# A change to a kernel

A Trainium2 kernel in Tile for eight cores. Each change is traced through the code before it is run; then its result is given, and at the end why.

## The inputs

From the reference program:

~~~python
D_MODEL = 2048
BATCH = 1
SEQ = 256
DEPTH = 2
CTX_LEN = 256
GRID_W = 64
EPS = 1e-6
HEAD_DIM = 128
ATTN_W = 3 * D_MODEL // 4
N_Q_HEADS = ATTN_W // HEAD_DIM
N_KV_HEADS = 4
Q_GROUP = N_Q_HEADS // N_KV_HEADS
KV_W = N_KV_HEADS * HEAD_DIM
ROPE_THETA = 10000.0
Q_BLOCK = 128
POOL_WINDOWS = (2, 4, 8, 16)
POOL_W = D_MODEL // 4
POOL_GROUP = POOL_W // len(POOL_WINDOWS)
EVEN_IN = ATTN_W + 2 * KV_W + POOL_W
EVEN_MIX = ATTN_W + POOL_W
FFT_W = D_MODEL // 2
N_FFT_GROUPS = 4
FFT_GROUP = FFT_W // N_FFT_GROUPS
CONV_W = D_MODEL // 2
CONV_WIDTH = 3
ODD_IN = FFT_W + 3 * CONV_W
ODD_MIX = FFT_W + CONV_W
D_FF = -(-8 * D_MODEL // (3 * 256)) * 256
N_EVEN = (DEPTH + 1) // 2
N_ODD = DEPTH // 2
kernel_name = 'hybrid_attn_pool_fourier_conv_dit'
_drawn_inputs = setup_float32
def setup_float32(seed: int = 0) -> dict:
    key = jax.random.key(0)
    ks = jax.random.split(key, 24)
    nrm = jax.random.normal
    f32 = jnp.float32
    return {
        'x': nrm(ks[0], (BATCH, SEQ, D_MODEL), f32),
        'c': nrm(ks[1], (BATCH, D_MODEL), f32),
        'ctx': nrm(ks[2], (BATCH, CTX_LEN, D_MODEL), f32),
        'c_ctx': nrm(ks[3], (D_MODEL,), f32),
        'norm_g': 1.0 + 0.02 * nrm(ks[4], (DEPTH, 2, D_MODEL), f32),
        'w_mod': nrm(ks[5], (DEPTH, D_MODEL, 6 * D_MODEL), f32) * (0.5 * D_MODEL ** -0.5),
        'b_mod': 0.02 * nrm(ks[6], (DEPTH, 6 * D_MODEL), f32),
        'w_in_even': nrm(ks[7], (N_EVEN, D_MODEL, EVEN_IN), f32) * D_MODEL ** -0.5,
        'w_out_even': nrm(ks[8], (N_EVEN, EVEN_MIX, D_MODEL), f32) * EVEN_MIX ** -0.5,
        'q_norm_g': 1.0 + 0.02 * nrm(ks[9], (N_EVEN, HEAD_DIM), f32),
        'k_norm_g': 1.0 + 0.02 * nrm(ks[10], (N_EVEN, HEAD_DIM), f32),
        'w_pool': nrm(ks[11], (N_EVEN, len(POOL_WINDOWS), POOL_GROUP, POOL_GROUP), f32) * POOL_GROUP ** -0.5,
        'pool_scale': 1.0 + 0.02 * nrm(ks[12], (N_EVEN, POOL_W), f32),
        'w_in_odd': nrm(ks[13], (N_ODD, D_MODEL, ODD_IN), f32) * D_MODEL ** -0.5,
        'w_out_odd': nrm(ks[14], (N_ODD, ODD_MIX, D_MODEL), f32) * ODD_MIX ** -0.5,
        'conv_w': nrm(ks[15], (N_ODD, CONV_WIDTH, CONV_W), f32) * CONV_WIDTH ** -0.5,
        'w_ffn_gate': nrm(ks[16], (DEPTH, D_MODEL, D_FF), f32) * D_MODEL ** -0.5,
        'w_ffn_up': nrm(ks[17], (DEPTH, D_MODEL, D_FF), f32) * D_MODEL ** -0.5,
        'w_ffn_down': nrm(ks[18], (DEPTH, D_FF, D_MODEL), f32) * D_FF ** -0.5,
        'final_g': 1.0 + 0.02 * nrm(ks[19], (D_MODEL,), f32),
    }
def setup_float32(seed=0):
    import zlib
    import numpy as np
    out = dict(_drawn_inputs(seed))
    spreads = {}
    factors = {'ctx': 3.8,
     'norm_g': 4.27,
     'q_norm_g': 8.0,
     'k_norm_g': 8.0,
     'pool_scale': 8.0,
     'final_g': 2.908}
    for name, (base, spread) in spreads.items():
        noise = np.random.default_rng([zlib.crc32(name.encode()), seed]).standard_normal(out[name].shape)
        drawn = base * np.exp(spread * noise) if base else spread * noise
        out[name] = __import__('jax').numpy.asarray(drawn.astype(out[name].dtype))
    for name, factor in factors.items():
        out[name] = (out[name] * factor).astype(out[name].dtype)
    return out
def setup_inputs():
    return {k: jnp.asarray(v).astype(jnp.bfloat16) for k, v in setup_float32(0).items()}
~~~

## The kernel

This version passes the check below. Parts that the changes do not touch are left out, as marked.

~~~python
from contextlib import ExitStack
import ml_dtypes
import numpy as np
import concourse.bass as bass
from concourse import mybir
BF = mybir.dt.bfloat16
F32 = mybir.dt.float32
ALU = mybir.AluOpType
ACTF = mybir.ActivationFunctionType
AXX = mybir.AxisListType.X
AXES = ("core_a", "core_b", "hbm")
PAIRS = ("core_a", "core_b")
GROUP = [list(range(8))]
D = 2048
KC = 16
FF = 704
EPS = 1e-6
RING = 18
WINDOW = 900
MODW = 1408
def input_shard_spec():
    return {
        "c": (None, AXES),
        "c_ctx": (AXES,),
        "w_mod": (None, AXES, None),
        "w_out_even": (None, None, AXES),
        "w_out_odd": (None, None, AXES),
        "w_ffn_gate": (None, None, AXES),
        "w_ffn_up": (None, None, AXES),
        "w_ffn_down": (None, None, AXES),
        "conv_w": (None, None, AXES),
        "w_pool": (None, PAIRS, None, None),
        "pool_scale": (None, PAIRS),
        "final_g": (AXES,),
    }
# ... lines 36 to 42 left out
    rc = np.stack([cos, cos], axis=2).reshape(256, 128)
# ... lines 44 to 52 left out
        at = a.T
        for hf in range(2):
# ... lines 55 to 62 left out
    for hf in range(2):
# ... lines 64 to 70 left out
def kernel(tc, ins, outs):
    nc = tc.nc
    es = ExitStack()
    with es:
        es.enter_context(tc.manual_schedule(engines={mybir.EngineType.PE, mybir.EngineType.DVE, mybir.EngineType.Activation}))
        _body(tc, nc, ins, outs, es)
def _body(tc, nc, ins, outs, es):
    sb = es.enter_context(tc.tile_pool(name="sb", bufs=1))
    att_cm = tc.tile_pool(name="att", bufs=1)
    att = att_cm.__enter__()
    ps = es.enter_context(tc.tile_pool(name="ps", bufs=2, space=bass.MemoryType.PSUM))
# ... lines 82 to 86 left out
    t_id = nc.inline_tensor(id_np, name="t_id")
    V, S, P, T = nc.vector, nc.scalar, nc.gpsimd, nc.tensor
    spid = nc.sync.partition_id()
    sg, sh_ = spid // 2, spid % 2
    chain = []
    SYNC = mybir.DependencyInfo(mybir.DependencyClass.Sync, mybir.DependencyReason.DATA)
    def wdma(out, in_, kb):
        i = nc.sync.dma_start(out=out, in_=in_)
        tot = kb
        for prev, n in reversed(chain):
            if tot >= WINDOW:
                tc.add_manual_dep(i.ins, prev.ins.name, SYNC, reason="dma window")
                break
            tot += n
        chain.append((i, kb))
    nstream = [0]
    def exchange(out_ap, in_ap):
        nstream[0] += 1
        with tc.collective(replica_groups=GROUP, shared_outs=[out_ap], sems=1, stream=f"x{nstream[0] % 4}") as cc:
            (recv,) = cc.sems
            inc = cc.remote_dma_broadcast_einops(out_ap, in_ap, remote_sem=recv, repeat="R p f -> S p R f")
            cc.wait_inc(recv, inc, acquire=[out_ap])
    def bank():
        return ps.tile([128, 512], F32, tag="bank", bufs=6, name="bank")
    def sm():
        return ps.tile([128, 512], F32, tag="sm", bufs=2, name="sm")
    def smb():
        return ps.tile([128, 1024], BF, tag="sm", bufs=2, name="smb")
    cT = sb.tile([128, 2, 2], BF, name="cT")
    S.dma_start(out=cT[:, :, 0], in_=ins["c"][0].rearrange("(k p) -> p k", p=128))
    S.dma_start(out=cT[:, :, 1], in_=ins["c_ctx"][:].rearrange("(k p) -> p k", p=128))
    ident = sb.tile([128, 128], BF, name="ident")
    S.dma_start(out=ident[:], in_=t_id[:])
    scf = att.tile([128, 2, 2], F32, name="silu_f")
    sc = sb.tile([128, 2, 2, 2], BF, name="silu_c")
# ... lines 122 to 126 left out
    rows0 = att.tile([96, 128], BF, name="rows0")
    rows1 = att.tile([96, 128], BF, name="rows1")
    rows2 = att.tile([96, 128], BF, name="rows2")
    V.memset(rows2[64:96], 0.0)
    S.dma_start(out=rows0[:], in_=ins["b_mod"][0].rearrange("(j p) -> j p", p=128))
    S.dma_start(out=rows1[:], in_=ins["b_mod"][1].rearrange("(j p) -> j p", p=128))
    S.dma_start(out=rows2[0:64], in_=ins["norm_g"][:].rearrange("l i (j p) -> (l i j) p", p=128))
    S.dma_start(out=rows2[64:65], in_=ins["pool_scale"][:])
    S.dma_start(out=rows2[65:68], in_=ins["conv_w"][0])
    S.dma_start(out=rows2[68:70], in_=ins["final_g"][:].rearrange("(k p) -> k p", p=128))
    rope = att.tile([128, 2, 2, 128], F32, name="rope")
    gq = att.tile([128, 128], BF, name="gq")
    gk = att.tile([128, 128], BF, name="gk")
    pmat = att.tile([128, 2, 128], BF, name="pmat")
    wpool = att.tile([128, 128], BF, name="wpool")
    dct = sb.tile([128, 2, 256], BF, name="dct")
    cnt = sb.tile([128, 2, 2, 256], BF, name="cnt")
    ones = sb.tile([128, 128], BF, name="ones")
    V.memset(ones[:], 1.0)
    nhalf = sb.tile([128, 8], F32, name="nhalf")
    V.memset(nhalf[:], -0.5)
    ones32 = att.tile([128, 128], F32, name="ones32")
    P.memset(ones32[:], 1.0)
    def rstd_of(ssq, out, n):
        m = sb.tile([128, 8], F32, tag="rs_m", bufs=4, name="rs_m")
        w = out.shape[1]
        V.tensor_scalar(m[:, 0:w], ssq, 1.0 / n, EPS, ALU.mult, ALU.add)
        P.tensor_tensor(out, m[:, 0:w], nhalf[:, 0:w], ALU.pow)
    pieces = []
    def ring():
        return sb.tile([128, 2816], BF, tag="ring", bufs=RING, name="ring")
    def mod_cols(lo, hi):
        return [(c0, min(c0 + MODW, hi)) for c0 in range(lo, hi, MODW)]
    def plan_mod(layer, lo, hi):
        for c0, c1 in mod_cols(lo, hi):
            def f(c0=c0, c1=c1):
                t = ring()
                v = t[:, 0:2 * (c1 - c0)].rearrange("p (k c) -> p k c", k=2)
                for k in range(2):
                    wdma(v[:, k], ins["w_mod"][layer][k * 128:k * 128 + 128, c0:c1], (c1 - c0) // 4)
                return v
            pieces.append((("mod", layer, c0), f))
    def plan_out(name, layer):
        for h, (k0, k1) in enumerate(((0, 11), (11, 16))):
            def f(k0=k0, k1=k1):
                t = ring()
                v = t[:, 0:256 * (k1 - k0)].rearrange("p (k c) -> p k c", c=256)
                for a in range(k0, k1, 6):
                    b = min(a + 6, k1)
                    wdma(v[:, a - k0:b - k0], ins[name][0][a * 128:b * 128].rearrange("(k p) c -> p k c", p=128), 64 * (b - a))
                return v
            pieces.append((("out", layer, h), f))
    def w_out(layer, k, m):
        h = int(k >= 11)
        return get(("out", layer, h))[:, k - 11 * h, m * 128:(m + 1) * 128]
    def plan_gu(layer):
        for h in range(8):
            def f(h=h):
                t = ring()
                v = t[:].rearrange("p (k c) -> p k c", k=2)
                for i, nm in enumerate(("w_ffn_gate", "w_ffn_up")):
                    wdma(v[:, :, i * FF:(i + 1) * FF],
                         ins[nm][layer][h * 256:h * 256 + 256].rearrange("(k p) c -> p k c", p=128), 352)
                return v
            pieces.append((("gu", layer, h), f))
    def plan_dn(layer):
        for h in range(5):
            def f(h=h):
                t = ring()
                w = ins["w_ffn_down"][layer]
                if h < 4:
                    for i in range(2):
                        r = 2 * h + i
                        wdma(t[:, i * 1280:(i + 1) * 1280].rearrange("p (k c) -> p k c", k=5),
                             w[r * FF:r * FF + 640].rearrange("(k p) c -> p k c", p=128), 320)
                    wdma(t[0:64, 2560:2816], w[h * FF + 640:h * FF + FF], 32)
                else:
                    wdma(t[0:64, 0:1024].rearrange("p (r c) -> p r c", r=4),
                         w.rearrange("(r q) c -> q r c", q=FF)[640:FF, 4:8], 128)
                return t
            pieces.append((("dn", layer, h), f))
    def w_dn(layer, r, k, m):
        if k < 5:
            o = (r % 2) * 1280 + k * 256 + m * 128
            return get(("dn", layer, r // 2))[:, o:o + 128]
        if r < 4:
            return get(("dn", layer, r))[0:64, 2560 + m * 128:2688 + m * 128]
        o = (r - 4) * 256 + m * 128
        return get(("dn", layer, 4))[0:64, o:o + 128]
    loaded = {}
    nloaded = [0]
    def prefetch(upto):
        while nloaded[0] < min(upto, len(pieces)):
            k, f = pieces[nloaded[0]]
            loaded[k] = f()
            nloaded[0] += 1
    index = {}
    def get(key):
        prefetch(index[key] + 1)
        return loaded[key]
    def used(key):
        prefetch(index[key] + 1 + RING)
    xt = sb.tile([128, 4, D], BF, tag="xt", bufs=1, name="xt")
    def load_x():
        wdma(xt[:, 0:1], ins["x"][0][bass.ds(sh_ * 128, 128), :].rearrange("(o p) c -> p o c", o=1), 512)
        wdma(xt[:, 1:2], ins["x"][0][bass.ds((1 - sh_) * 128, 128), :].rearrange("(o p) c -> p o c", o=1), 512)
        wdma(xt[:, 2], ins["ctx"][0, 0:128], 512)
        wdma(xt[:, 3], ins["ctx"][0, 128:256], 512)
    win = sb.tile([128, KC, 768], BF, tag="win", bufs=1, name="win")
# ... lines 236 to 251 left out
    def load_win2():
        w2 = sb.tile([128, KC, 768], BF, tag="win", bufs=1, name="win2")
        win2[0] = w2
        for h in range(2):
            rows = ins["w_in_odd"][0][h * 1024:h * 1024 + 1024]
            dst = w2[:, h * 8:h * 8 + 8]
            for o, n, src in ((0, 256, sg * 256), (256, 128, spid * 128 + 1024), (384, 128, spid * 128 + 2048), (512, 128, spid * 128 + 3072)):
                wdma(dst[:, :, o:o + n], rows[:, bass.ds(src, n)].rearrange("(k p) c -> p k c", p=128), 512)
    def load_tabs():
        wdma(dct[:].rearrange("p (o k) f -> p o k f", o=1), t_dc[bass.ds(sh_, 1)].rearrange("o p k f -> p o k f"), 128)
        wdma(cnt[:], t_cn[:], 256)
    plan_mod(0, 0, 4096)
    pieces.append(("x", load_x))
    pieces.append(("win", load_win))
    plan_mod(0, 4096, 12288)
    plan_out("w_out_even", 0)
    plan_mod(1, 0, 4096)
    plan_gu(0)
    plan_dn(0)
    plan_mod(1, 4096, 12288)
    pieces.append(("win2", load_win2))
    pieces.append(("tabs", load_tabs))
    plan_out("w_out_odd", 1)
    plan_gu(1)
    plan_dn(1)
    for i, (k, f) in enumerate(pieces):
        index[k] = i
    class ModJob:
        def __init__(self, layer, lo, hi, w):
            self.layer, self.lo, self.hi, self.w = layer, lo, hi, w
            self.cols = mod_cols(lo, hi)
            self.acc = None
        def steps(self):
            w2 = 2 * self.w
            self.acc = sm()
            for c0, c1 in self.cols:
                v = get(("mod", self.layer, c0))
                for q in range((c1 - c0) // 128):
                    j = (c0 - self.lo) // 128 + q
                    for k in range(2):
                        T.matmul(self.acc[:, j * w2:(j + 1) * w2], v[:, k, q * 128:(q + 1) * 128],
                                 sc[:, k, 0:self.w].rearrange("p w e -> p (w e)"), start=(k == 0), stop=(k == 1))
                used(("mod", self.layer, c0))
            return self
        def send(self):
            n = (self.hi - self.lo) // 128 * self.w
            snd = sb.tile([128, n], F32, tag="mod_s", bufs=2, name="mod_s")
            V.tensor_reduce(snd[:], self.acc[:, 0:2 * n].rearrange("p (f e) -> p f e", e=2), AXX, ALU.add)
            self.rcv = sb.tile([128, 8, n], F32, tag="mod_r", bufs=2, name="mod_r")
            exchange(self.rcv[:], snd[:])
            return self
        def result(self):
            n = (self.hi - self.lo) // 128 * self.w
            m = sb.tile([128, n], F32, name=f"mod_{self.layer}_{self.lo}")
            V.tensor_reduce(m[:], self.rcv[:].rearrange("p r f -> p f r"), AXX, ALU.add)
            if self.w == 1:
                V.tensor_tensor(m[:], m[:], bT[self.layer][:, self.lo // 128:self.hi // 128], ALU.add)
            return m
# ... lines 310 to 312 left out
    pt = smb()
# ... lines 314 to 316 left out
    vecT = sb.tile([128, 288], F32, name="vecT")
# ... lines 318 to 321 left out
    cw = [vecT[:, 161 + j:162 + j] for j in range(3)]
    fg = [vecT[:, 164 + m:165 + m] for m in range(2)]
    ssx = att.tile([128, 6], F32, name="ssx")
    rsx = att.tile([128, 4], F32, name="rsx")
    junk = att.tile([128, D], BF, tag="j1", bufs=1, name="junk")
    junk2 = att.tile([128, 128], BF, name="junk2")
    hT = sb.tile([128, KC, 512], BF, tag="hT", bufs=1, name="hT")
    a0 = att.tile([128, 32, 2], F32, name="a0")
    kvc = [bank(), bank()]
    kvx = [bank(), bank()]
    qx = bank()[:, 0:384]
    def side_stats(s):
        c0 = 2 * s
        S.activation(junk[:], xt[:, c0], ACTF.Square, accum_out=ssx[:, c0:c0 + 1])
        jv = att.tile([128, D // 2], BF, tag="j2", bufs=1, name="jv")
        hi = xt[:, c0 + 1, 1024:2048]
        V.tensor_tensor_reduce(jv[:], hi, hi, 1.0, 0.0, ALU.mult, ALU.add, ssx[:, 4 + s:5 + s])
        S.activation(junk[:, 0:1024], xt[:, c0 + 1, 0:1024], ACTF.Square, accum_out=ssx[:, c0 + 1:c0 + 2])
        V.tensor_tensor(ssx[:, c0 + 1:c0 + 2], ssx[:, c0 + 1:c0 + 2], ssx[:, 4 + s:5 + s], ALU.add)
        rstd_of(ssx[:, 2 * s:2 * s + 2], rsx[:, 2 * s:2 * s + 2], D)
        return None
    def side_rb(s):
        dgx = att.tile([128, 2, 128], F32, tag="dgx", bufs=2, name="dgx")
        for i in range(2):
            V.tensor_scalar(dgx[:, i], ident[:], rsx[:, 2 * s + i:2 * s + i + 1], None, ALU.mult)
        pr = sm()
        T.matmul(pr[:, 0:256], ones32[:], dgx[:].rearrange("p i f -> p (i f)"), start=True, stop=True)
        rB = att.tile([128, 256], F32, tag="rB", bufs=2, name="rB")
        S.copy(rB[:], pr[:, 0:256])
        return rB
    nmod = [0]
    def side_h(s, rB, jp):
        pt = smb()
        for jj in range(2):
            for i in range(2):
                T.transpose(pt[:, (2 * jj + i) * 128:(2 * jj + i + 1) * 128], xt[:, 2 * s + i, (2 * jp + jj) * 128:(2 * jp + jj + 1) * 128], ident[:])
        hn = att.tile([128, 2, 256], F32, tag="hn", bufs=4, name="hn")
        V.tensor_tensor(hn[:], pt[:, 0:512].rearrange("p (j t) -> p j t", j=2), rB[:].unsqueeze(1).to_broadcast([128, 2, 256]), ALU.mult)
        for jj in range(2):
            j = 2 * jp + jj
            dst = hT[:, j, 256 * s:256 * s + 256]
            nmod[0] += 1
            if nmod[0] % 4:
                S.activation(dst, hn[:, jj], ACTF.Identity, bias=a0[:, j, s:s + 1], scale=a0[:, 16 + j, s:s + 1])
            else:
                V.tensor_scalar(dst, hn[:, jj], a0[:, 16 + j, s:s + 1], a0[:, j, s:s + 1], ALU.mult, ALU.add)
    def kv_x(j):
        st, sp = j == 0, j == KC - 1
        for i in range(2):
            T.matmul(kvx[i][:, 0:384], hT[:, j, i * 128:i * 128 + 128], win[:, j, 384:768], start=st, stop=sp)
    def kv_c(j):
        st, sp = j == 0, j == KC - 1
        for i in range(2):
            T.matmul(kvc[i][:, 0:256], hT[:, j, 256 + i * 128:384 + i * 128], win[:, j, 384:640], start=st, stop=sp)
    v4 = lambda ap: ap.rearrange("p (a b f) -> p a b f", a=2, b=2)
    with tc.manual_schedule(engines={mybir.EngineType.Pool}):
        side_stats(0)
        rB0 = side_rb(0)
        m00 = j00.result()
        m0v = m00[:].rearrange("p (j w) -> p j w", w=2)
        for w in range(2):
            V.tensor_tensor(a0[:, :, w], m0v[:, :, w], bT[0][:, 0:32], ALU.add)
            V.scalar_tensor_tensor(a0[:, 16:32, w], a0[:, 16:32, w], 1.0, gT(0, 0), ALU.add, ALU.mult)
        side_stats(1)
        for jp in range(8):
            side_h(0, rB0, jp)
            if jp:
                kv_x(2 * jp - 2)
                kv_x(2 * jp - 1)
            if jp == 3:
                rB1 = side_rb(1)
        cq = att.tile([128, 128], F32, name="cq")
        sq_ = att.tile([128, 2, 2, 32], F32, name="sq_")
        ck = att.tile([128, 2, 128], F32, name="ck")
        sk = att.tile([128, 2, 2, 2, 32], F32, name="sk")
        P.tensor_tensor(cq[:], rope[:, 0, 0], gq[:], ALU.mult)
        P.tensor_tensor(sq_[:, :, 0], v4(rope[:, 0, 1])[:, :, 0], v4(gq[:])[:, :, 1], ALU.mult)
        P.tensor_tensor(sq_[:, :, 1], v4(rope[:, 0, 1])[:, :, 1], v4(gq[:])[:, :, 0], ALU.mult)
        for h in range(2):
            P.tensor_tensor(ck[:, h], rope[:, h, 0], gk[:], ALU.mult)
            P.tensor_tensor(sk[:, h, :, 0], v4(rope[:, h, 1])[:, :, 0], v4(gk[:])[:, :, 1], ALU.mult)
            P.tensor_tensor(sk[:, h, :, 1], v4(rope[:, h, 1])[:, :, 1], v4(gk[:])[:, :, 0], ALU.mult)
    kv_x(14)
    kv_x(15)
    for jp in range(8):
        side_h(1, rB1, jp)
        if jp >= 1:
            kv_c(2 * jp - 2)
            kv_c(2 * jp - 1)
    kv_c(14)
    kv_c(15)
    for j in range(KC):
        T.matmul(qx, hT[:, j, 0:128], win[:, j, 0:384], start=(j == 0), stop=(j == KC - 1))
    prefetch(index["win"] + 1 + RING)
    ssk = att.tile([128, 7], F32, name="ssk")
    rsk = att.tile([128, 7], F32, name="rsk")
# ... lines 418 to 420 left out
    t1 = att.tile([128, 2, 128], F32, tag="hn", bufs=4, name="kt1")
    t2 = att.tile([128, 2, 2, 2, 32], F32, tag="hn", bufs=4, name="kt2")
    kn = att.tile([128, 4, 128], F32, tag="hn", bufs=4, name="kn")
    kh = att.tile([128, 2, 4, 128], BF, tag="hn", bufs=4, name="kh")
    for h in range(2):
        V.tensor_tensor(t1[:, h], kvx[h][:, 0:128], ck[:, h], ALU.mult)
        kv = v4(kvx[h][:, 0:128])
        for b in range(2):
            V.tensor_tensor(t2[:, h, :, b], kv[:, :, 1 - b], sk[:, h, :, b], ALU.mult)
    V.tensor_tensor(t1[:], t1[:], t2[:].rearrange("p h a b f -> p h (a b f)"), ALU.add)
    for h in range(2):
        V.tensor_scalar(kn[:, h], t1[:, h], rsk[:, h:h + 1], None, ALU.mult)
        V.scalar_tensor_tensor(kn[:, 2 + h], kvc[h][:, 0:128], rsk[:, 2 + h:3 + h], gk[:], ALU.mult, ALU.mult)
    vn = att.tile([128, 4, 128], BF, name="vn")
    un = att.tile([128, 2, 128], BF, name="un")
    S.copy(kh[:, 0], kn[:])
    for h in range(2):
        S.copy(un[:, h], kvx[h][:, 256:384])
        S.copy(vn[:, h], kvx[h][:, 128:256])
        S.copy(vn[:, 2 + h], kvc[h][:, 128:256])
    V.tensor_tensor(kh[:, 1], kn[:], kh[:, 0], ALU.subtract)
    kT = att.tile([128, 2, 4, 128], BF, tag="j2", bufs=1, name="kT")
    qT = att.tile([128, 2, 3, 128], BF, name="qT")
    ptk = smb()
    for e in range(2):
        for i in range(4):
            T.transpose(ptk[:, (4 * e + i) * 128:(4 * e + i + 1) * 128], kh[:, e, i], ident[:])
    qt1 = att.tile([128, 3, 128], F32, tag="dgx", bufs=2, name="qt1")
    qt2 = att.tile([128, 3, 128], F32, tag="dgx", bufs=2, name="qt2")
    qh = att.tile([128, 2, 3, 128], BF, name="qh")
    q3 = qx.rearrange("p (h f) -> p h f", h=3)
    q5 = qx.rearrange("p (h a b f) -> p h a b f", h=3, a=2, b=2)
    qt25 = qt2[:].rearrange("p h (a b f) -> p h a b f", a=2, b=2)
    V.tensor_tensor(qt1[:], q3, cq[:].unsqueeze(1).to_broadcast([128, 3, 128]), ALU.mult)
    for b in range(2):
        V.tensor_tensor(qt25[:, :, :, b], q5[:, :, :, 1 - b], sq_[:, :, b].unsqueeze(1).to_broadcast([128, 3, 2, 32]), ALU.mult)
    V.tensor_tensor(qt1[:], qt1[:], qt2[:], ALU.add)
    V.tensor_copy(qh[:, 0], qt1[:])
    V.tensor_tensor(qh[:, 1], qt1[:], qh[:, 0], ALU.subtract)
    S.copy(kT[:].rearrange("p e i f -> p (e i f)"), ptk[:])
    for h in range(3):
        S.activation(junk2[:], q3[:, h], ACTF.Square, accum_out=ssk[:, 4 + h:5 + h])
    rstd_of(ssk[:, 4:7], rsk[:, 4:7], 128)
    pp = sm()
    for h in range(2):
        T.matmul(pp[:, 0:128], un[:, h], pmat[:, h], start=(h == 0), stop=(h == 1))
    plT = att.tile([128, 128], BF, name="plT")
    S.copy(plT[:], pp[:, 0:128])
    pt = smb()
    for e in range(2):
        for i in range(3):
            T.transpose(pt[:, (3 * e + i) * 128:(3 * e + i + 1) * 128], qh[:, e, i], ident[:])
    V.tensor_copy(qT[:].rearrange("p e i f -> p (e i f)"), pt[:, 0:768])
    mx = att.tile([128, 3], F32, name="mx")
    qs = att.tile([128, 3], F32, name="qs")
    sums = att.tile([128, 3], F32, name="sums")
    rsum = att.tile([128, 3], F32, name="rsum")
    pm = att.tile([128, 3, 512], BF, tag="j1", bufs=1, name="pm")
    V.tensor_scalar(qs[:], rsk[:, 4:7], float(128 ** -0.5), None, ALU.mult)
    for h in range(3):
        so = bank()[:]
        for n_, (eq, ek) in enumerate(((0, 0), (0, 1), (1, 0))):
            T.matmul(so, qT[:, eq, h], kT[:, ek].rearrange("p i f -> p (i f)"), start=(n_ == 0), stop=(n_ == 2))
        V.reduce_max(mx[:, h:h + 1], so, axis=AXX)
        V.tensor_scalar(mx[:, h:h + 1], mx[:, h:h + 1], qs[:, h:h + 1], -1.0, ALU.mult, ALU.mult)
        S.activation(pm[:, h], so, ACTF.Exp, bias=mx[:, h:h + 1], scale=qs[:, h:h + 1], accum_out=sums[:, h:h + 1])
    mine = att.tile([128, 4, 128], BF, name="mine")
    mix0 = sb.tile([128, 2, 8, 256], BF, tag="xt", bufs=1, name="mix0")
    pp = sm()
    T.matmul(pp[:, 0:128], wpool[:], plT[:], start=True, stop=True)
    V.tensor_scalar(mine[:, 3], pp[:, 0:128], pscale, None, ALU.mult)
    xo = att.tile([128, 2, 256], BF, name="xo")
    V.tensor_copy(xo[:, 0:1], xt[:, bass.ds(vh, 1), bass.ds(vpid * 256, 256)])
    V.tensor_copy(xo[:, 1:2], xt[:, bass.ds(1 - vh, 1), bass.ds(vpid * 256, 256)])
    pT = att.tile([128, 3, 4, 128], BF, name="pT")
    def norm_p(h):
        V.reciprocal(rsum[:, h:h + 1], sums[:, h:h + 1])
        V.tensor_scalar(pm[:, h], pm[:, h], rsum[:, h:h + 1], None, ALU.mult)
        pt = smb()
        for k in range(4):
            T.transpose(pt[:, k * 128:(k + 1) * 128], pm[:, h, k * 128:(k + 1) * 128], ident[:])
        S.copy(pT[:, h].rearrange("p k f -> p (k f)"), pt[:, 0:512])
    def pv(h):
        ov = bank()
        for k in range(4):
            T.matmul(ov[:, 0:128], vn[:, k], pT[:, h, k], start=(k == 0), stop=(k == 3))
        V.tensor_copy(mine[:, h], ov[:, 0:128])
# ... lines 508 to 511 left out
    pv(1)
    exchange(mix0[:, 0], mine[:, 0:2].rearrange("p i f -> p (i f)"))
    pv(2)
    exchange(mix0[:, 1], mine[:, 2:4].rearrange("p i f -> p (i f)"))
    xres = sb.tile([128, 2, 256], F32, name="xres")
    pt = smb()
    for m in range(2):
        for h in range(2):
            T.transpose(pt[:, m * 256 + h * 128:m * 256 + h * 128 + 128], xo[:, h, m * 128:(m + 1) * 128], ident[:])
    V.tensor_copy(xres[:], pt[:, 0:512].rearrange("p (m t) -> p m t", m=2))
    j01 = ModJob(0, 4096, 12288, 1).steps().send()
    att_cm.__exit__(None, None, None)
    late = es.enter_context(tc.tile_pool(name="late", bufs=1, reuse_waits="tile"))
    def rest_of(layer, job):
        m = job.result()[:].rearrange("p (c j) -> p c j", c=4)
        o = sb.tile([128, 4, 2], F32, name=f"own{layer}")
        V.tensor_copy(o[:], m[:, :, bass.ds(vpid * 2, 2)])
        a = sb.tile([128, 16], F32, name=f"amp{layer}")
        V.scalar_tensor_tensor(a[:], m[:, 2], 1.0, gT(layer, 1), ALU.add, ALU.mult)
        return o[:, 0], m[:, 1], a[:], o[:, 3]
    class Gather:
        def __init__(self, hf, gate, psrc):
            tk = slice(hf * 128, hf * 128 + 128)
            self.snd = late.tile([128, 258], BF, tag="xs", bufs=2, name="xs")
            self.sq = late.tile([128, 2, 128], BF, tag="xsq", bufs=2, name="xsq")
            for m in range(2):
                V.scalar_tensor_tensor(xres[:, m, tk], psrc[:, m], gate[:, m:m + 1], xres[:, m, tk], ALU.mult, ALU.add)
            S.activation(self.sq[:], xres[:, :, tk], ACTF.Square)
            V.tensor_copy(self.snd[:, 0:256].rearrange("p (m t) -> p m t", m=2), xres[:, :, tk])
        def send(self):
            pq = sm()
            for m in range(2):
                T.matmul(pq[:, 0:1], self.sq[:, m], ones[:, 0:1], start=(m == 0), stop=(m == 1))
            V.tensor_copy(self.snd[:, 256:257], pq[:, 0:1])
            V.tensor_tensor(self.snd[:, 257:258], pq[:, 0:1], self.snd[:, 256:257], ALU.subtract)
            rcv = late.tile([128, 8, 258], BF, tag="xr", bufs=2, name="xr")
            exchange(rcv[:], self.snd[:])
            return rcv
    def norm_mod(rcv, a, sh):
        ss = late.tile([128, 1], F32, tag="ss", bufs=2, name="ss")
        rs = late.tile([128, 1], F32, tag="rs", bufs=2, name="rs")
        V.tensor_reduce(ss[:], rcv[:, :, 256:258], mybir.AxisListType.XY, ALU.add)
        rstd_of(ss[:], rs[:], D)
        dg = late.tile([128, 128], BF, tag="dg", bufs=2, name="dg")
        V.tensor_scalar(dg[:], ident[:], rs[:], None, ALU.mult)
        pr = sm()
        T.matmul(pr[:, 0:128], ones[:], dg[:], start=True, stop=True)
        rb = late.tile([128, 128], BF, tag="rb", bufs=2, name="rb")
        V.tensor_copy(rb[:], pr[:, 0:128])
        h = late.tile([128, 16, 128], BF, tag="hh", bufs=2, name="hh")
        for c in range(4):
            V.tensor_tensor(h[:, 4 * c:4 * c + 4].rearrange("p (r m) t -> p r m t", m=2),
                            rcv[:, 2 * c:2 * c + 2, 0:256].rearrange("p r (m t) -> p r m t", m=2),
                            rb[:].unsqueeze(1).unsqueeze(1).to_broadcast([128, 2, 2, 128]), ALU.mult)
            for j in range(4 * c, 4 * c + 4):
                if j % 3 == 1:
                    S.activation(h[:, j], h[:, j], ACTF.Identity, bias=sh[:, j:j + 1], scale=a[:, j:j + 1])
                else:
                    V.tensor_scalar(h[:, j], h[:, j], a[:, j:j + 1], sh[:, j:j + 1], ALU.mult, ALU.add)
        return h
    def run_out(layer, gate, order, rhs):
        po = [sm(), sm()]
        def proj(hf, n0, n1):
            for n in range(n0, n1):
                k = order[n]
                for m in range(2):
                    T.matmul(po[hf][:, m * 128:(m + 1) * 128], w_out(layer, k, m), rhs(n, hf), start=(n == 0 and m == 0), stop=(n == 15), skip_group_check=True)
        def src(hf):
            return po[hf][:, 0:256].rearrange("p (m t) -> p m t", m=2)
        proj(0, 0, 8)
        proj(1, 0, 8)
        proj(0, 8, 16)
        ga = Gather(0, gate, src(0))
        proj(1, 8, 16)
        r0 = ga.send()
        r1 = Gather(1, gate, src(1)).send()
        used(("out", layer, 1))
        return [r0, r1]
    order0 = [3 * g + i for g in range(4) for i in range(2)] + [k for g in range(4) for k in (3 * g + 2, 12 + g)]
    def rhs0(n, hf):
        p, g, i = n // 8, n % 8 // 2, n % 2
        return mix0[:, p, 2 * g + hf, i * 128:(i + 1) * 128]
    gate01, sh02, amp02, gate02 = rest_of(0, j01)
    rc = run_out(0, gate01, order0, rhs0)
    j10 = ModJob(1, 0, 4096, 1).steps().send()
    acs = [late.tile([128, 6, 128], BF, name=f"ac{i}") for i in range(2)]
    for t in acs:
        V.memset(t[64:128, 5], 0.0)
    CHUNKS = ((0, 1, 2), (5, 6, 7, 8), (3, 4, 9, 10))
    def ffn(layer, rc, a, sh, finish, fill):
        def act_part(hf, gu, piece):
            ac = acs[hf]
            k0 = 3 * piece
            x_, y_, z_ = gu
            sg_ = late.tile([128, 3, 128], BF, tag="sg", bufs=2, name="sg")
            bk = lambda t, p0, c0, n: t[p0:p0 + 64, c0 * 128:(c0 + n) * 128].rearrange("p (k t) -> p k t", t=128)
            if piece == 0:
                S.activation(sg_[:].rearrange("p k t -> p (k t)"), x_[:, 0:384], ACTF.Silu)
                V.tensor_tensor(ac[0:64, 0:3], bk(y_, 64, 0, 3), sg_[0:64], ALU.mult)
                V.tensor_tensor(ac[64:128, 0:3], bk(y_, 0, 1, 3), sg_[64:128], ALU.mult)
            else:
                S.activation(sg_[:, 0:2].rearrange("p k t -> p (k t)"), z_[:, 0:256], ACTF.Silu)
                S.activation(sg_[0:64, 2], y_[0:64, 0:128], ACTF.Silu)
                V.tensor_tensor(ac[64:128, 3:5], bk(z_, 0, 2, 2), sg_[64:128, 0:2], ALU.mult)
                V.tensor_tensor(ac[0:64, 3], y_[64:128, 384:512], sg_[0:64, 0], ALU.mult)
                V.tensor_tensor(ac[0:64, 4:6], bk(z_, 64, 2, 2), sg_[0:64, 1:3], ALU.mult)
            rv = rvs[hf][:, piece]
            exchange(rv, ac[:, k0:k0 + 3].rearrange("p k t -> p (k t)"))
            return rv
        rvs = [sb.tile([128, 2, 8, 384], BF, tag="hT", bufs=1, name="rva"),
               late.tile([128, 2, 8, 384], BF, tag="rvb", bufs=1, name="rvb")]
        h = norm_mod(rc[0], a, sh)
        gu = [bank(), bank(), bank()]
        for k in range(16):
            if k == 9:
                hb = norm_mod(rc[1], a, sh)
            v = get(("gu", layer, k // 2))
            for t, cs in zip(gu, CHUNKS):
                for i, c in enumerate(cs):
                    T.matmul(t[:, i * 128:(i + 1) * 128], v[:, k % 2, c * 128:(c + 1) * 128], h[:, k], start=(k == 0 and i == 0), stop=(k == 15 and i == len(cs) - 1), skip_group_check=True)
        rv = [[act_part(0, gu, 0), act_part(0, gu, 1)], []]
        gu = [bank(), bank(), bank()]
        for piece, ts in enumerate(((0, 1), (2,))):
            for t in ts:
                for i, c in enumerate(CHUNKS[t]):
                    for k in range(16):
                        v = get(("gu", layer, k // 2))
                        T.matmul(gu[t][:, i * 128:(i + 1) * 128], v[:, k % 2, c * 128:(c + 1) * 128], hb[:, k], start=(k == 0), stop=(k == 15), skip_group_check=True)
            rv[1].append(act_part(1, gu, piece))
        for k in range(8):
            used(("gu", layer, k))
        def down(hf, piece, po):
            for m in range(2):
                for kk in range(3):
                    k = 3 * piece + kk
                    n = 128 if k < 5 else 64
                    for r in range(8):
                        T.matmul(po[:, m * 128:(m + 1) * 128], w_dn(layer, r, k, m), rv[hf][piece][0:n, r, kk * 128:(kk + 1) * 128],
                                 start=(piece == 0 and m == 0 and kk == 0 and r == 0), stop=(k == 5 and r == 7), skip_group_check=True)
        def src(po):
            return po[:, 0:256].rearrange("p (m t) -> p m t", m=2)
        pa_ = sm()
        down(0, 0, pa_)
        down(0, 1, pa_)
        ga = finish(0, src(pa_))
        pb_ = sm()
        down(1, 0, pb_)
        ra = ga.send()
        down(1, 1, pb_)
        gb = finish(1, src(pb_))
        for k in range(5):
            used(("dn", layer, k))
        fill()
        rb = gb.send()
        return [ra, rb]
    rc = ffn(0, rc, amp02, sh02, lambda hf, src: Gather(hf, gate02, src), lambda: None)
    m10 = j10.result()
    a11 = sb.tile([128, 16], F32, name="a11")
    V.scalar_tensor_tensor(a11[:], m10[:, 16:32], 1.0, gT(1, 0), ALU.add, ALU.mult)
    j11 = ModJob(1, 4096, 12288, 1).steps().send()
    get("win2")
    w2 = win2[0]
    fT = late.tile([128, 2, 256], BF, tag="fy", bufs=1, name="fT")
    uu = late.tile([128, 258], BF, name="uu")
    bgt = late.tile([128, 256], BF, name="bgt")
    cgt = late.tile([128, 256], BF, name="cgt")
    V.memset(uu[:, 0:1], 0.0)
    V.memset(uu[:, 257:258], 0.0)
    pTt = late.tile([128, 2, 256], BF, name="pTt")
    for hf in range(2):
        tk = slice(hf * 128, hf * 128 + 128)
        h = norm_mod(rc[hf], a11[:], m10[:, 0:16])
        lf, lc = bank(), bank()
        for k in range(16):
            for t, cs in ((lf, (0, 1)), (lc, (2, 3, 4))):
                for i, c in enumerate(cs):
                    T.matmul(t[:, i * 128:(i + 1) * 128], w2[:, k, c * 128:(c + 1) * 128], h[:, k], start=(k == 0 and i == 0), stop=(k == 15 and i == len(cs) - 1), skip_group_check=True)
        S.copy(fT[:, :, tk], lf[:, 0:256].rearrange("p (c t) -> p c t", c=2))
        S.copy(cgt[:, tk], lc[:, 128:256])
        V.tensor_tensor(uu[:, 1 + hf * 128:129 + hf * 128], lc[:, 256:384], cgt[:, tk], ALU.mult)
        S.copy(bgt[:, tk], lc[:, 0:128])
        pp = sm()
        for kc in range(2):
            T.matmul(pp[:, 0:256], fT[:, kc, tk], dct[:, kc], start=(kc == 0), stop=(kc == 1))
        V.tensor_copy(pTt[:, hf], pp[:, 0:256])
    mine1 = late.tile([128, 2, 256], BF, name="mine1")
    mix1 = sb.tile([128, 2, 8, 256], BF, tag="xt", bufs=1, name="mix1")
    yy = late.tile([128, 256], F32, tag="fy", bufs=1, name="yy")
    V.tensor_scalar(yy[:], uu[:, 0:256], cw[0], None, ALU.mult)
    V.scalar_tensor_tensor(yy[:], uu[:, 1:257], cw[1], yy[:], ALU.mult, ALU.add)
    V.scalar_tensor_tensor(yy[:], uu[:, 2:258], cw[2], yy[:], ALU.mult, ALU.add)
    V.tensor_tensor(mine1[:, 0], yy[:], bgt[:], ALU.mult)
    exchange(mix1[:, 0], mine1[:, 0])
    pp = sm()
    i = 0
    for tcn in range(2):
        for cs in range(2):
            T.matmul(pp[:, 0:256], pTt[:, tcn, cs * 128:(cs + 1) * 128], cnt[:, cs, tcn], start=(i == 0), stop=(i == 3))
            i += 1
    S.copy(mine1[:, 1], pp[:, 0:256])
    exchange(mix1[:, 1], mine1[:, 1])
    gate11, sh12, amp12, gate12 = rest_of(1, j11)
    def rhs1(n, hf):
        return mix1[:, n // 8, n % 8, hf * 128:(hf + 1) * 128]
    rc = run_out(1, gate11, [8 + r for r in range(8)] + list(range(8)), rhs1)
    oo = sb.tile([128, 2, 8, 256], BF, tag="xt", bufs=1, name="oo")
    class Final:
        def __init__(self, hf, src):
            self.hf = hf
            tk = slice(hf * 128, hf * 128 + 128)
            self.sq = late.tile([128, 2, 128], BF, tag="xsq", bufs=2, name="xsq")
            self.yb = late.tile([128, 2, 128], BF, tag="sg", bufs=2, name="yb")
            for m in range(2):
                V.scalar_tensor_tensor(xres[:, m, tk], src[:, m], gate12[:, m:m + 1], xres[:, m, tk], ALU.mult, ALU.add)
            S.activation(self.sq[:], xres[:, :, tk], ACTF.Square)
            for m in range(2):
                V.tensor_scalar(self.yb[:, m], xres[:, m, tk], fg[m], None, ALU.mult)
        def send(self):
            hf = self.hf
            pq = sm()
            for m in range(2):
                T.matmul(pq[:, 0:1], self.sq[:, m], ones[:, 0:1], start=(m == 0), stop=(m == 1))
            pt = smb()
            for m in range(2):
                T.transpose(pt[:, m * 128:(m + 1) * 128], self.yb[:, m], ident[:])
            snd = late.tile([128, 258], BF, tag="xs", bufs=2, name="xs")
            S.copy(snd[:, 0:256], pt[:, 0:256])
            V.tensor_copy(snd[:, 256:257], pq[:, 0:1])
            V.tensor_tensor(snd[:, 257:258], pq[:, 0:1], snd[:, 256:257], ALU.subtract)
            rv = late.tile([128, 8, 258], BF, tag="xr", bufs=2, name="xr")
            exchange(rv[:], snd[:])
            ss = late.tile([128, 1], F32, tag="ss", bufs=2, name="ss")
            rs = late.tile([128, 1], F32, tag="rs", bufs=2, name="rs")
            def out():
                V.tensor_reduce(ss[:], rv[:, :, 256:258], mybir.AxisListType.XY, ALU.add)
                rstd_of(ss[:], rs[:], D)
                o = oo[:, hf]
                V.tensor_scalar(o, rv[:, :, 0:256], rs[:], None, ALU.mult)
                S.dma_start(out=outs[0][0, hf * 128:hf * 128 + 128], in_=o.rearrange("p r f -> p (r f)"))
            return out
# ... lines 752 to 754 left out
~~~

## The check

Each version is built for the chip and then run in the instruction-level simulator with its race detector on. The run must end, and the outputs must be finite and agree with the reference within bounds. A version can fail by a data race, a semaphore race, a deadlock, NaN or inf, wrong values, a read of memory that it has not written, or a refusal by the build. The simulator fills memory that was never written with NaN and refuses most reads of bytes that still belong to an earlier tile. Tile gives a tile its slot at its first write; tiles of one tag take their slots in the order in which the code first writes them, while other ready work may be reordered; a deadlock over slots is found when the kernel is built.

## Change 1, to the kernel above

~~~diff
--- before.py
+++ after.py
@@ -16,7 +16,8 @@
 FF = 704
 EPS = 1e-6
 RING = 18
-WINDOW = 900
+WINDOW = 1000
+NARROW = 640
 MODW = 1408
 def input_shard_spec():
     return {
@@ -90,11 +91,12 @@
     sg, sh_ = spid // 2, spid % 2
     chain = []
     SYNC = mybir.DependencyInfo(mybir.DependencyClass.Sync, mybir.DependencyReason.DATA)
+    window = [WINDOW]
     def wdma(out, in_, kb):
         i = nc.sync.dma_start(out=out, in_=in_)
         tot = kb
         for prev, n in reversed(chain):
-            if tot >= WINDOW:
+            if tot >= window[0]:
                 tc.add_manual_dep(i.ins, prev.ins.name, SYNC, reason="dma window")
                 break
             tot += n
@@ -147,6 +149,10 @@
     V.memset(nhalf[:], -0.5)
     ones32 = att.tile([128, 128], F32, name="ones32")
     P.memset(ones32[:], 1.0)
+    def warm(n):
+        t = bank()
+        for _ in range(n):
+            T.matmul(t[:], ones[:], ones[:].unsqueeze(1).to_broadcast([128, 4, 128]), start=True, stop=True)
     def rstd_of(ssq, out, n):
         m = sb.tile([128, 8], F32, tag="rs_m", bufs=4, name="rs_m")
         w = out.shape[1]
@@ -268,6 +274,7 @@
     plan_mod(1, 0, 4096)
     plan_gu(0)
     plan_dn(0)
+    pieces.append(("narrow", lambda: window.__setitem__(0, NARROW)))
     plan_mod(1, 4096, 12288)
     pieces.append(("win2", load_win2))
     pieces.append(("tabs", load_tabs))
@@ -350,11 +357,13 @@
         S.copy(rB[:], pr[:, 0:256])
         return rB
     nmod = [0]
-    def side_h(s, rB, jp):
+    def side_t(s, jp):
         pt = smb()
         for jj in range(2):
             for i in range(2):
                 T.transpose(pt[:, (2 * jj + i) * 128:(2 * jj + i + 1) * 128], xt[:, 2 * s + i, (2 * jp + jj) * 128:(2 * jp + jj + 1) * 128], ident[:])
+        return pt
+    def side_h(s, rB, jp, pt):
         hn = att.tile([128, 2, 256], F32, tag="hn", bufs=4, name="hn")
         V.tensor_tensor(hn[:], pt[:, 0:512].rearrange("p (j t) -> p j t", j=2), rB[:].unsqueeze(1).to_broadcast([128, 2, 256]), ALU.mult)
         for jj in range(2):
@@ -383,13 +392,18 @@
             V.tensor_tensor(a0[:, :, w], m0v[:, :, w], bT[0][:, 0:32], ALU.add)
             V.scalar_tensor_tensor(a0[:, 16:32, w], a0[:, 16:32, w], 1.0, gT(0, 0), ALU.add, ALU.mult)
         side_stats(1)
+        pts = [side_t(0, 0), side_t(0, 1)]
         for jp in range(8):
-            side_h(0, rB0, jp)
+            side_h(0, rB0, jp, pts[jp])
+            if jp == 3:
+                rB1 = side_rb(1)
+            if jp < 6:
+                pts.append(side_t(0, jp + 2))
+            else:
+                pts.append(side_t(1, jp - 6))
             if jp:
                 kv_x(2 * jp - 2)
                 kv_x(2 * jp - 1)
-            if jp == 3:
-                rB1 = side_rb(1)
         cq = att.tile([128, 128], F32, name="cq")
         sq_ = att.tile([128, 2, 2, 32], F32, name="sq_")
         ck = att.tile([128, 2, 128], F32, name="ck")
@@ -401,11 +415,14 @@
             P.tensor_tensor(ck[:, h], rope[:, h, 0], gk[:], ALU.mult)
             P.tensor_tensor(sk[:, h, :, 0], v4(rope[:, h, 1])[:, :, 0], v4(gk[:])[:, :, 1], ALU.mult)
             P.tensor_tensor(sk[:, h, :, 1], v4(rope[:, h, 1])[:, :, 1], v4(gk[:])[:, :, 0], ALU.mult)
-    kv_x(14)
-    kv_x(15)
     for jp in range(8):
-        side_h(1, rB1, jp)
-        if jp >= 1:
+        side_h(1, rB1, jp, pts[8 + jp])
+        if jp < 6:
+            pts.append(side_t(1, jp + 2))
+        if jp == 0:
+            kv_x(14)
+            kv_x(15)
+        else:
             kv_c(2 * jp - 2)
             kv_c(2 * jp - 1)
     kv_c(14)
@@ -441,6 +458,7 @@
     V.tensor_tensor(kh[:, 1], kn[:], kh[:, 0], ALU.subtract)
     kT = att.tile([128, 2, 4, 128], BF, tag="j2", bufs=1, name="kT")
     qT = att.tile([128, 2, 3, 128], BF, name="qT")
+    warm(8)
     ptk = smb()
     for e in range(2):
         for i in range(4):
@@ -466,6 +484,7 @@
         T.matmul(pp[:, 0:128], un[:, h], pmat[:, h], start=(h == 0), stop=(h == 1))
     plT = att.tile([128, 128], BF, name="plT")
     S.copy(plT[:], pp[:, 0:128])
+    warm(5)
     pt = smb()
     for e in range(2):
         for i in range(3):
@@ -477,6 +496,7 @@
     rsum = att.tile([128, 3], F32, name="rsum")
     pm = att.tile([128, 3, 512], BF, tag="j1", bufs=1, name="pm")
     V.tensor_scalar(qs[:], rsk[:, 4:7], float(128 ** -0.5), None, ALU.mult)
+    warm(2)
     for h in range(3):
         so = bank()[:]
         for n_, (eq, ek) in enumerate(((0, 0), (0, 1), (1, 0))):
@@ -486,6 +506,7 @@
         S.activation(pm[:, h], so, ACTF.Exp, bias=mx[:, h:h + 1], scale=qs[:, h:h + 1], accum_out=sums[:, h:h + 1])
     mine = att.tile([128, 4, 128], BF, name="mine")
     mix0 = sb.tile([128, 2, 8, 256], BF, tag="xt", bufs=1, name="mix0")
+    j01 = ModJob(0, 4096, 12288, 1).steps().send()
     pp = sm()
     T.matmul(pp[:, 0:128], wpool[:], plT[:], start=True, stop=True)
     V.tensor_scalar(mine[:, 3], pp[:, 0:128], pscale, None, ALU.mult)
@@ -519,7 +540,7 @@
         for h in range(2):
             T.transpose(pt[:, m * 256 + h * 128:m * 256 + h * 128 + 128], xo[:, h, m * 128:(m + 1) * 128], ident[:])
     V.tensor_copy(xres[:], pt[:, 0:512].rearrange("p (m t) -> p m t", m=2))
-    j01 = ModJob(0, 4096, 12288, 1).steps().send()
+    warm(18)
     att_cm.__exit__(None, None, None)
     late = es.enter_context(tc.tile_pool(name="late", bufs=1, reuse_waits="tile"))
     def rest_of(layer, job):
@@ -547,7 +568,7 @@
             rcv = late.tile([128, 8, 258], BF, tag="xr", bufs=2, name="xr")
             exchange(rcv[:], self.snd[:])
             return rcv
-    def norm_mod(rcv, a, sh):
+    def norm_mod(rcv, a, sh, fill=0):
         ss = late.tile([128, 1], F32, tag="ss", bufs=2, name="ss")
         rs = late.tile([128, 1], F32, tag="rs", bufs=2, name="rs")
         V.tensor_reduce(ss[:], rcv[:, :, 256:258], mybir.AxisListType.XY, ALU.add)
@@ -556,14 +577,16 @@
         V.tensor_scalar(dg[:], ident[:], rs[:], None, ALU.mult)
         pr = sm()
         T.matmul(pr[:, 0:128], ones[:], dg[:], start=True, stop=True)
+        if fill:
+            warm(fill)
         rb = late.tile([128, 128], BF, tag="rb", bufs=2, name="rb")
         V.tensor_copy(rb[:], pr[:, 0:128])
         h = late.tile([128, 16, 128], BF, tag="hh", bufs=2, name="hh")
-        for c in range(4):
-            V.tensor_tensor(h[:, 4 * c:4 * c + 4].rearrange("p (r m) t -> p r m t", m=2),
-                            rcv[:, 2 * c:2 * c + 2, 0:256].rearrange("p r (m t) -> p r m t", m=2),
-                            rb[:].unsqueeze(1).unsqueeze(1).to_broadcast([128, 2, 2, 128]), ALU.mult)
-            for j in range(4 * c, 4 * c + 4):
+        for c, n in ((0, 1), (1, 1), (2, 2), (4, 2), (6, 2)):
+            V.tensor_tensor(h[:, 2 * c:2 * c + 2 * n].rearrange("p (r m) t -> p r m t", m=2),
+                            rcv[:, c:c + n, 0:256].rearrange("p r (m t) -> p r m t", m=2),
+                            rb[:].unsqueeze(1).unsqueeze(1).to_broadcast([128, n, 2, 128]), ALU.mult)
+            for j in range(2 * c, 2 * c + 2 * n):
                 if j % 3 == 1:
                     S.activation(h[:, j], h[:, j], ACTF.Identity, bias=sh[:, j:j + 1], scale=a[:, j:j + 1])
                 else:
@@ -594,6 +617,7 @@
     gate01, sh02, amp02, gate02 = rest_of(0, j01)
     rc = run_out(0, gate01, order0, rhs0)
     j10 = ModJob(1, 0, 4096, 1).steps().send()
+    warm(14)
     acs = [late.tile([128, 6, 128], BF, name=f"ac{i}") for i in range(2)]
     for t in acs:
         V.memset(t[64:128, 5], 0.0)
@@ -620,7 +644,7 @@
             return rv
         rvs = [sb.tile([128, 2, 8, 384], BF, tag="hT", bufs=1, name="rva"),
                late.tile([128, 2, 8, 384], BF, tag="rvb", bufs=1, name="rvb")]
-        h = norm_mod(rc[0], a, sh)
+        h = norm_mod(rc[0], a, sh, 5)
         gu = [bank(), bank(), bank()]
         for k in range(16):
             if k == 9:
@@ -668,7 +692,6 @@
     m10 = j10.result()
     a11 = sb.tile([128, 16], F32, name="a11")
     V.scalar_tensor_tensor(a11[:], m10[:, 16:32], 1.0, gT(1, 0), ALU.add, ALU.mult)
-    j11 = ModJob(1, 4096, 12288, 1).steps().send()
     get("win2")
     w2 = win2[0]
     fT = late.tile([128, 2, 256], BF, tag="fy", bufs=1, name="fT")
@@ -678,42 +701,57 @@
     V.memset(uu[:, 0:1], 0.0)
     V.memset(uu[:, 257:258], 0.0)
     pTt = late.tile([128, 2, 256], BF, name="pTt")
+    def dft(hf):
+        pp = sm()
+        for kc in range(2):
+            T.matmul(pp[:, 0:256], fT[:, kc, hf * 128:hf * 128 + 128], dct[:, kc], start=(kc == 0), stop=(kc == 1))
+        V.tensor_copy(pTt[:, hf], pp[:, 0:256])
+    mine1 = late.tile([128, 2, 256], BF, name="mine1")
+    mix1 = sb.tile([128, 2, 8, 256], BF, tag="xt", bufs=1, name="mix1")
+    yy = late.tile([128, 256], F32, name="yy")
+    def conv(lo, hi):
+        V.tensor_scalar(yy[:, lo:hi], uu[:, lo:hi], cw[0], None, ALU.mult)
+        V.scalar_tensor_tensor(yy[:, lo:hi], uu[:, lo + 1:hi + 1], cw[1], yy[:, lo:hi], ALU.mult, ALU.add)
+        V.scalar_tensor_tensor(yy[:, lo:hi], uu[:, lo + 2:hi + 2], cw[2], yy[:, lo:hi], ALU.mult, ALU.add)
+        V.tensor_tensor(mine1[:, 0, lo:hi], yy[:, lo:hi], bgt[:, lo:hi], ALU.mult)
+    warm(4)
+    h = norm_mod(rc[0], a11[:], m10[:, 0:16], 5)
     for hf in range(2):
         tk = slice(hf * 128, hf * 128 + 128)
-        h = norm_mod(rc[hf], a11[:], m10[:, 0:16])
         lf, lc = bank(), bank()
         for k in range(16):
+            if hf == 0 and k == 10:
+                hb = norm_mod(rc[1], a11[:], m10[:, 0:16])
             for t, cs in ((lf, (0, 1)), (lc, (2, 3, 4))):
                 for i, c in enumerate(cs):
                     T.matmul(t[:, i * 128:(i + 1) * 128], w2[:, k, c * 128:(c + 1) * 128], h[:, k], start=(k == 0 and i == 0), stop=(k == 15 and i == len(cs) - 1), skip_group_check=True)
+        h = hb
         S.copy(fT[:, :, tk], lf[:, 0:256].rearrange("p (c t) -> p c t", c=2))
         S.copy(cgt[:, tk], lc[:, 128:256])
         V.tensor_tensor(uu[:, 1 + hf * 128:129 + hf * 128], lc[:, 256:384], cgt[:, tk], ALU.mult)
         S.copy(bgt[:, tk], lc[:, 0:128])
-        pp = sm()
-        for kc in range(2):
-            T.matmul(pp[:, 0:256], fT[:, kc, tk], dct[:, kc], start=(kc == 0), stop=(kc == 1))
-        V.tensor_copy(pTt[:, hf], pp[:, 0:256])
-    mine1 = late.tile([128, 2, 256], BF, name="mine1")
-    mix1 = sb.tile([128, 2, 8, 256], BF, tag="xt", bufs=1, name="mix1")
-    yy = late.tile([128, 256], F32, tag="fy", bufs=1, name="yy")
-    V.tensor_scalar(yy[:], uu[:, 0:256], cw[0], None, ALU.mult)
-    V.scalar_tensor_tensor(yy[:], uu[:, 1:257], cw[1], yy[:], ALU.mult, ALU.add)
-    V.scalar_tensor_tensor(yy[:], uu[:, 2:258], cw[2], yy[:], ALU.mult, ALU.add)
-    V.tensor_tensor(mine1[:, 0], yy[:], bgt[:], ALU.mult)
-    exchange(mix1[:, 0], mine1[:, 0])
-    pp = sm()
-    i = 0
-    for tcn in range(2):
-        for cs in range(2):
-            T.matmul(pp[:, 0:256], pTt[:, tcn, cs * 128:(cs + 1) * 128], cnt[:, cs, tcn], start=(i == 0), stop=(i == 3))
-            i += 1
-    S.copy(mine1[:, 1], pp[:, 0:256])
-    exchange(mix1[:, 1], mine1[:, 1])
+        if hf == 0:
+            conv(0, 127)
+        if hf == 1:
+            dft(0)
+            dft(1)
+            pp = sm()
+            i = 0
+            for tcn in range(2):
+                for cs in range(2):
+                    T.matmul(pp[:, 0:256], pTt[:, tcn, cs * 128:(cs + 1) * 128], cnt[:, cs, tcn], start=(i == 0), stop=(i == 3))
+                    i += 1
+            S.copy(mine1[:, 1], pp[:, 0:256])
+            exchange(mix1[:, 1], mine1[:, 1])
+            conv(127, 256)
+            exchange(mix1[:, 0], mine1[:, 0])
+    j11 = ModJob(1, 4096, 12288, 1).steps().send()
+    warm(8)
     gate11, sh12, amp12, gate12 = rest_of(1, j11)
     def rhs1(n, hf):
-        return mix1[:, n // 8, n % 8, hf * 128:(hf + 1) * 128]
-    rc = run_out(1, gate11, [8 + r for r in range(8)] + list(range(8)), rhs1)
+        return mix1[:, 1 - n // 8, n % 8, hf * 128:(hf + 1) * 128]
+    rc = run_out(1, gate11, list(range(16)), rhs1)
+    warm(16)
     oo = sb.tile([128, 2, 8, 256], BF, tag="xt", bufs=1, name="oo")
     class Final:
         def __init__(self, hf, src):
~~~

### Trace

1. Hunks, in order.
 - `WINDOW` goes from 900 to 1000, and `NARROW = 640` is new.
 - `wdma` reads `window[0]`.
 - `warm(n)` writes a `bank` tile with n matmuls of `ones`.
 - A ringless piece `"narrow"` sits after `plan_dn(0)`.
 - `side_h` is split into `side_t` (transposes into `sm`) and the rest. `pts` runs two ahead, and `side_rb(1)` moves before `kv_x`.
 - `kv_x(14/15)` moves into the second loop.
 - `warm` calls are added around attention, and `j01` moves before `mine[:, 3]`.
 - `norm_mod` gets `fill` and a new chunk list.
 - `j11` moves after the odd mixer.
 - The odd mixer is rewritten: `dft`, `conv`, `hb`, `yy` without `tag="fy"`, the two `mix1` exchanges swapped, and `rhs1`/order changed.

2. Window. With 640 and the 512 that each `win2` DMA passes as `kb`, `tot` is 512 at the first look back and 1024 at the second, so the dependency goes on the DMA two back. Every `prev` was appended earlier, so the added edges point backward only. The lambda of `"narrow"` returns None and `get("narrow")` is never called.

3. Ring counts. Indices: mod0 0-2, x 3, win 4, mod0 5-10, out 11-12, mod1 13-15, gu 16-23, dn 24-28, narrow 29, mod1 30-35, win2 36, tabs 37, out 38-39, gu 40-47, dn 48-52.
 `prefetch(upto)` loads indices below `upto`, and `used` passes index+19.
 - End of `j01` (10): up to 28. Live 11-28 = 18 tiles, which fits 18 slots.
 - `out` 12: up to 30. Live 13-28 and 30 = 17.
 - `j10` (15): up to 33. Live 16-28 and 30-33 = 17.
 - `dn` 28: up to 46. Live 30-35, 38-39 and 40-46 = 15.
 Does the later `j11` make `get("win2")` wait on a ring slot that only `j11` frees? Pieces 30-35 keep six slots and fifteen are in use, so no.

4. `sm`, two slots. `pts[0]` and `pts[1]` fill both. At jp=0, `side_h` reads `pts[0]` on VectorE before `side_t(0, 2)` is issued. At jp=3, `pts[3]` is read, then `pr` of `side_rb(1)` takes a slot while `pts[4]` holds the other. `S.copy(rB[:], pr[:, 0:256])` is issued before `side_t(0, 5)` needs it back. At jp=6 and 7 `side_t(1, 0)` and `side_t(1, 1)` become `pts[8]` and `pts[9]`. In the second loop, jp=5 appends `side_t(1, 7)` as `pts[15]`, and jp=7 reads `pts[15]`. Indices agree and each slot's reader precedes its next writer.

5. `kv_x(14)` at jp=0 reads `hT[:, 14, 0:256]`, written by `side_h(0, rB0, 7, ...)` in the first loop. `kv_c(0)` comes at jp=1 and 12, 13 at jp=7, then 14 and 15. Every j occurs once, so start and stop still match.

6. `warm`. Output is PSUM fp32, 512 columns, one bank; operands are bf16 SBUF written by `V.memset(ones[:], 1.0)`. The tile is never read. The moving operand is `[128, 4, 128]` against `[128, 512]`: 512 elements on both sides. The Trainium skill does not say whether the builder wants equal ranks, so a small doubt stays. Slots: `kvx`, `kvc`, `qx` take five of six, and `warm(8)` takes the sixth; later `warm` tiles reuse a slot whose only user was TensorE. Before `warm(4)`, the six `gu` banks have all been read by `act_part`, earlier in program order.

7. `j01` early. `acc` takes one `sm` slot, 64 blocks × 2 = 128 columns, and is freed by the `tensor_reduce` of `send`. `mod_r` and `mod_s` have two slots: j00, j01, with j00's already read by `result`. The following `pp = sm()` has the other slot. The `x{n % 4}` streams rotate in the same order on every core, as the code has no core-dependent branch.

8. `norm_mod` chunks (0,1), (1,1), (2,2), (4,2), (6,2) cover ranks 0-7 once and `h` 0-15 once; views are `[128, n, 2, 128]` on all sides.

9. Odd mixer. `hb` is made at hf=0, k=10; two `hh` slots hold `h` and `hb`. `conv(0, 127)` reads `uu` up to column 128, written at hf=0 (1 to 128). `conv(127, 256)` reads 127 to 257; 129-256 come at hf=1, 257 from the memset. In `rhs1`, n=0..7 reads `mix1[:, 1]` with k=0..7, the Fourier rows; n=8..15 reads `mix1[:, 0]` with k=8..15, the convolution. Pairing is preserved.

10. `yy` had shared the one `fy` slot with `fT`. Now `yy` is written at hf=0 while `fT` is still needed, so it has its own 1024 bytes. Does it fit? Bytes per partition in `sb`: ring 18 × 5632 = 101376; xt 16384; win 24576; hT 16384. Sum 158720. Add vecT 1152, dct 1024, cnt 2048, ident and ones 512, mod_s 512, mod_r 4096, the four `mod_` results 256+256+128+256 = 896, xres 2048: 171008. Small tiles (cT 8, sc 16, nhalf 32, rs_m 128, own 64, amp 128, a11 64) make 171448.

11. `late`: xs 1032, xsq 1024, xr 8256, ss and rs 16, dg 512, rb 512, hh 8192, ac 3072, sg 1536, rvb 12288, fT 1024, uu 516, bgt 512, cgt 512, pTt 1024, mine1 1024. Sum 41052 before, 42076 with `yy`.
 Totals: 171448 + 41052 = 212500 before, 171448 + 42076 = 213524 after.

12. The Trainium skill's SBUF page gives 224 KiB active less a 16 KiB descriptor scratch, about 208 KiB = 212992. Before, 492 bytes are left; after, the sum is 532 over. Rounding each tile up to 32 bytes adds about 236 (cT 24, sc 16, ss and rs 112, uu 28, xs 56): 212736 before still fits, 213760 after is 768 over. Does `att` give room? It is exited before `late` opens, so it is already outside the sum. Are other bytes freed by the diff? No hunk removes an SBUF tile or lowers `RING`; tag `fy` remains at 1024 for `fT`. Unprinted `sb` tiles could only add. The one soft point is the exact limit, which the page rounds.

13. Weighing. The orders, slots, indices and mixer pairing traced above close. The open fault is space: the single extra 1024-byte tile `yy` passes a limit that the printed tiles nearly filled. It would be met at build, before anything runs. The forecast is a refusal for lack of SBUF; the remaining chance is that the builder's limit lies slightly above 208 KiB, in which case the version is expected to pass.

Verdict before the run: the build refuses it (chance of passing: 30 in 100).

### Result

The version was refused by the build.

~~~text
ValueError: Not enough space for pool "late" with 41.28125 kb per partition, max_allocated=0 in MemoryType.SB. There was 40.375 kb per partition left
Pool allocated at kernel.py:628
~~~

## Trying a fix

Steps 10 to 12 found this: `yy` without `tag="fy"` adds 1 KiB, so pool "late" asks for 41.28125 kb where 40.375 kb is left. `fT` is still live, so `yy` needs another slot: the first `h` in tag `hh` is dead by `conv(0, 127)`.

~~~diff
--- before.py
+++ after.py
@@ -709,5 +709,5 @@
     mine1 = late.tile([128, 2, 256], BF, name="mine1")
     mix1 = sb.tile([128, 2, 8, 256], BF, tag="xt", bufs=1, name="mix1")
-    yy = late.tile([128, 256], F32, name="yy")
+    yy = late.tile([128, 256], F32, tag="hh", bufs=2, name="yy")
     def conv(lo, hi):
         V.tensor_scalar(yy[:, lo:hi], uu[:, lo:hi], cw[0], None, ALU.mult)
~~~

The request falls to 40.28125 kb, 96 bytes under the space left, since 1024 bytes fit a 4096-byte slot. First writes in `hh` run `h`, `hb`, `yy`; `conv(0, 127)` already depends on the matmuls that read `h` last, and `ffn(1)` needs the slot only after `conv(127, 256)`. No wait circle is visible. The remaining risk is a fault in the moved jobs, the `warm` tiles or the narrower window that the refusal hid. Chance of passing: 80 in 100.

The patched version passed the check.

The run confirms that the pool fits once `yy` takes a `hh` slot, and that no second fault stops the check; the patched version was not run on a chip. The patch cures the fault for the check and keeps every part of the change. `yy` now waits for `h` to be released, an order that its data already imposed. The 16384-byte `hT` slot, free between the two calls of `ffn`, looks able to hold `yy` as well; no run tested that.

## Why change 1 failed

The rule comes from the build's allocator: pool `late` must fit in what the other SBUF pools leave, each tag counted once per slot at its largest tile. Before the change, `tag="fy", bufs=1` let `yy` share the slot of `fT`, which protected the passing kernel. The change gave up that sharing so that `conv(0, 127)` can write `yy` while `dft` still has to read `fT`.

On a chip. The build refuses this version, so no program exists and nothing reaches a chip.

The trace in hindsight. The forecast of the trace was right and by the right cause; steps 10 to 12 decided it. The raw `late` sum of 42076 is correct. Rounding each tile up to 32 bytes adds 112 for `ss` and `rs`, 56 for `xs` and 28 for `uu`, and gives the 42272 bytes of the message.

False in step 12: "492 bytes are left" before the change, where the message implies 96; "532 over" and "768 over", where it is 928. Against a limit of 212992, the 768 falls 160 short. The printed `sb` tiles, 171488 when rounded, leave 41504 of the 212992, where the message reports 41344: 160 bytes less.

The result settles the doubt about the limit as far as it decides the build: the message gives the space left for `late`, not the limit itself. Step 6 also says that later `warm` tiles "reuse a slot whose only user was TensorE", which the code does not show: other `bank` tiles such as `kvx`, `so` and `gu` are read by VectorE or ScalarE, and Tile's waits cover either case. The doubt in step 6 about the `warm` operand is settled by the patched version, which keeps those calls and passes.

To carry over. When a change takes a tile out of a shared tag so that two tiles can live together, add up that pool per tag, each tile rounded up to 32 bytes, against what the other pools leave. In a kernel with 96 bytes to spare, one extra 1024-byte tile decides the build.
